# A change to a kernel

A Trainium2 kernel in raw Bass. Each change is traced through the code before it is run; then its result is given, and at the end why.

## The inputs

From the reference program:

~~~python
D_MODEL = 1024
BATCH = 1
SEQ = 256
DEPTH = 1
DEC_BATCH = 1
DEC_SEQ = 1024
PAST_LEN = 128
N_ATT_HEADS = 16
N_KV_GROUPS = 4
ATT_HEAD_DIM = D_MODEL // N_ATT_HEADS
ATT_WIDTH = N_ATT_HEADS * ATT_HEAD_DIM
KV_WIDTH = N_KV_GROUPS * ATT_HEAD_DIM
WINDOW = 128
BLOCK = 128
N_MLSTM_HEADS = 4
MLSTM_WIDTH = D_MODEL
MLSTM_HEAD_DIM = MLSTM_WIDTH // N_MLSTM_HEADS
CHUNK = 128
FORGET_BIAS = 3.0
D_FF = 2816
CONV_WIDTH = 3
EPS = 1e-6
SPLIT_SIZES = (ATT_WIDTH, KV_WIDTH, KV_WIDTH,
               MLSTM_WIDTH, MLSTM_WIDTH, MLSTM_WIDTH, MLSTM_WIDTH,
               2 * N_MLSTM_HEADS, 2 * N_MLSTM_HEADS, 2 * D_MODEL)
IN_WIDTH = int(sum(SPLIT_SIZES))
SPLIT_POINTS = tuple(int(c) for c in np.cumsum(SPLIT_SIZES)[:-1])
kernel_name = "hybrid_bidir_mlstm_swa_encoder"
F32 = jnp.float32
_drawn_inputs = setup_inputs
def setup_inputs(seed: int = 0) -> dict:
    key = jax.random.key(seed)
    ks = jax.random.split(key, 20)
    nrm = lambda k, shape, s: jax.random.normal(k, shape, F32) * s
    gain = lambda k, n: 1.0 + nrm(k, (DEPTH, n), 0.05)
    return {
        "x_prompt": nrm(ks[0], (BATCH, SEQ, D_MODEL), 1.0),
        "x_sample": nrm(ks[1], (DEC_BATCH, DEC_SEQ, D_MODEL), 1.0),
        "pre_mix_norm": gain(ks[2], D_MODEL),
        "w_in": nrm(ks[3], (DEPTH, D_MODEL, IN_WIDTH), D_MODEL ** -0.5),
        "b_in": nrm(ks[4], (DEPTH, IN_WIDTH), 0.02),
        "attn_sink": nrm(ks[5], (DEPTH, N_ATT_HEADS), 0.5),
        "mlstm_norm": gain(ks[6], MLSTM_WIDTH),
        "w_att_branch": nrm(ks[7], (DEPTH, ATT_WIDTH, D_MODEL), ATT_WIDTH ** -0.5),
        "w_mlstm_branch": nrm(ks[8], (DEPTH, MLSTM_WIDTH, D_MODEL), MLSTM_WIDTH ** -0.5),
        "w_out": nrm(ks[9], (DEPTH, D_MODEL, D_MODEL), D_MODEL ** -0.5),
        "post_mix_norm": gain(ks[10], D_MODEL),
        "pre_ffn_norm": gain(ks[11], D_MODEL),
        "w_ffn_up": nrm(ks[12], (DEPTH, D_MODEL, 2 * D_FF), D_MODEL ** -0.5),
        "ffn_conv_w": nrm(ks[13], (DEPTH, CONV_WIDTH, D_FF), CONV_WIDTH ** -0.5),
        "ffn_conv_b": nrm(ks[14], (DEPTH, D_FF), 0.02),
        "w_ffn_down": nrm(ks[15], (DEPTH, D_FF, D_MODEL), D_FF ** -0.5),
        "post_ffn_norm": gain(ks[16], D_MODEL),
    }
def setup_inputs(seed=0):
    import zlib
    import numpy as np
    out = dict(_drawn_inputs(seed))
    spreads = {}
    factors = {'attn_sink': 7.523, 'ffn_conv_b': 4.97}
    for name, (base, spread) in spreads.items():
        noise = np.random.default_rng([zlib.crc32(name.encode()), seed]).standard_normal(out[name].shape)
        drawn = base * np.exp(spread * noise) if base else spread * noise
        out[name] = __import__('jax').numpy.asarray(drawn.astype(out[name].dtype))
    for name, factor in factors.items():
        out[name] = (out[name] * factor).astype(out[name].dtype)
    return out
~~~

## The kernel

This version passes the check below. Parts that the changes do not touch are left out, as marked.

~~~python
import numpy as np
import concourse.bass as bass
from concourse import mybir
F32 = mybir.dt.float32
F32R = mybir.dt.float32r
ALU = mybir.AluOpType
ACT = mybir.ActivationFunctionType
AX = mybir.AxisListType
P = 128
D = 1024
KT = D // P
SEQ_A, SEQ_B = 256, 1024
T = SEQ_A + SEQ_B
# ... lines 14 to 20 left out
FT = FF // P
# ... lines 22 to 32 left out
M_UNITS, A_UNITS = 8, 7
# ... lines 34 to 39 left out
FRONT = 6
ITEMS = FT
BOTH = FT - FRONT
RING = 4
U_ITEM, U_DOWN = 2 * FRONT, 2 * FRONT + 2 * ITEMS
HT = FT // 2
PAIRS = KT // 2
BT = (T - SEQ_A) // 2
HALF = BT // 2
SUBS = [*range(FRONT // 2, HT), *range(FRONT // 2)]
SLICES = [(0, 3), (3, 6), (6, 9), (9, HT)]
DRING = 6
STEPS = PAIRS * len(SLICES)
U_END = U_DOWN + 2 * STEPS
S_POS = {"S2": 0, "S4": 1, "S3": 2, "S1": 3}
# ... lines 55 to 57 left out
AREA_1 = [(0, 3, 0), (3, 6, 11), (6, 8, 14), (8, HT, 3)]
AREA_2 = [(0, 3, 17), (3, 6, 22), (6, 8, 28), (8, HT, 25)]
SIDE_PIECES = [("fA", 0, 1, 0), ("fA", 1, 3, 1), ("B11", 0, 1, 11), ("B11", 1, 3, 12), ("B21", 0, 1, 14),
               ("B21", 1, 3, 15), ("fA", 3, 6, 3), ("B11", 3, 6, 17), ("B21", 3, 6, 22), ("fA", 6, 8, 6),
               ("fA", 8, HT, 8), ("B11", 6, 7, 28), ("B11", 7, 8, 25), ("B21", 6, 7, 29), ("B21", 7, 8, 20),
               ("B11", 8, HT, 30), ("B21", 8, 10, 26), ("B21", 10, HT, 21)]
N_FIRST = len(SIDE_PIECES)
for _n, (_, _name) in enumerate(DOWN):
    SIDE_PIECES += [(_name, *_p) for _p in (AREA_2 if _n in (1, 3) else AREA_1)]
# ... lines 67 to 82 stand in the diff
SQUARES = [("A", p) for p in range(PAIRS)] + [("C11", p) for p in range(PAIRS)]
SQUARES += [("C12", p) for p in range(PAIRS)] + [("C22", p) for p in range(PAIRS)]
# ... lines 85 to 92 left out
BLOCK_OF = {"P1": "A11", "P6": "S2", "P5": "S1", "P2": "A12", "P7": "S3", "P3": "S4", "P4": "A22"}
# ... lines 94 to 169 left out
def stored(c, i):
    front = sum(t % 2 == c for t in range(FRONT))
    items = sum(c in item_chunks(n) for n in range(i + 1))
    return 16 * (2 * front + (2 if c == 0 else 1) * items)
# ... lines 174 to 185 left out
def sums_done(n, step):
    return 4 * ITEMS + 2 * (n - FIRST_SUMS) + step
# ... lines 188 to 195 left out
def stored_rounds(r):
    return 16 * r
# ... lines 198 to 227 left out
    last = [("if", 0, 2)]
# ... lines 229 to 240 left out
    last = {}
# ... lines 242 to 246 left out
        last[bank] = (eng, count[eng])
# ... lines 248 to 250 left out
    return max(i for i, (u, _) in enumerate(BRANCH) if u == p % KT) + NBR * (p // KT)
# ... lines 252 to 257 left out
def build(nc, w, wdn, xt, cols, bvo, sink, outs):
# ... lines 259 to 266 left out
    s_d = nc.dram_tensor("weight_sum_scratch", (PAIRS, P, 4 * HT * P), F32).ap()
# ... lines 268 to 271 left out
    def at(name, off, shape, dt=F32):
        return nc.alloc_sbuf_tensor_at(name, shape, dt, offset=base + off)
# ... lines 274 to 322 left out
    r_f = at("r_f", 163904, [P, T])
    r_b = at("r_b", 169024, [P, T])
    r_m = at("r_m", 174144, [P, T])
# ... lines 326 to 329 left out
    r_rst = at("r_rst", 197312, [P, T])
# ... lines 331 to 367 left out
    res_a = [at(f"res_a{h}", SLOT_AT + m * 4096, [P, PAIRS, SEQ_A]) for h, m in enumerate((6, 16))]
    res_b2 = [at(f"res_b2{h}", SLOT_AT + m * 4096, [P, PAIRS, BT]) for h, m in enumerate((20, 30))]
    res_b1 = [[at(f"res_b1_0{h}", 196608 + 4096 * h, [P, PAIRS, HALF]) for h in range(2)],
              [at(f"res_b1_1{h}", SLOT_AT + m * 4096, [P, PAIRS, HALF]) for h, m in enumerate((6, 16))]]
    sq_y = [at("sq_y0", 204800, [P, BT]), at("sq_y1", SLOT_AT + 32 * 4096, [P, BT])]
# ... lines 373 to 379 stand in the diff
    du_raw = [at(f"down_raw{n}", lo, [P, 6, P]) for n, (_, lo) in enumerate(D_AT)]
    B_AT = [(3072, 23552), (14336, 39424), (29184, 8704)]
    blk_h = [at(f"block_h{n}", h, [P, HT, P], F32R) for n, (h, _) in enumerate(B_AT)]
    blk_l = [at(f"block_l{n}", lo, [P, HT, P], F32R) for n, (_, lo) in enumerate(B_AT)]
    blk_raw = [at(f"block_raw{n}", lo, [P, HT, P]) for n, (_, lo) in enumerate(B_AT)]
    ones = at("ones", 211552, [P, P])
    ps = nc.alloc_psum_tensor("ps", [P, 8, 512], F32)
    def sem(name):
        return nc.alloc_semaphore(name)
    s_unit = [sem(f"unit_landed{k}") for k in range(SLOTS)]
    s_split = sem("unit_split")
# ... lines 391 to 403 left out
    s_wh = sem("unit_hi_by_scalar")
# ... lines 405 to 407 left out
    s_bvo = sem("bias_vo_landed")
# ... lines 409 to 419 stand in the diff
    p_w = sem("inter_rows_stored")
# ... lines 421 to 494 left out
    s_f = [sem("f_stored0"), sem("f_stored1")]
    fr_b12 = sem("front_last_use_of_b12")
    w_sum = sem("w_sums")
# ... lines 498 to 503 left out
    d_lo = sem("side_piece_lo")
# ... lines 505 to 511 stand in the diff
    s_out = sem("out_stored")
# ... lines 513 to 523 left out
    def side_tile(name, u, part):
        _, a, b, m = SIDE_PIECES[PIECE_OF[(name, u)][0]]
        return slots[(m, b - a)][:, u - a, part]
    def load_token_round(eng, m, r):
        for k in range(2):
            src = f_d[2 * SUBS[m] + k, :, SEQ_A:T].rearrange("p (h r t) -> p h r t", h=2, r=2)
            eng.dma_start(stage[:, 2 * k:2 * k + 2], src[:, :, r]).then_inc(s_tl, 16)
    def store_token_round(eng, m, r):
        eng.dma_start(t_d[m, r].rearrange("p (k t) -> p k t", k=4), stage[:]).then_inc(s_tst, 16)
# ... lines 533 to 591 left out
        return sum(updates(d, n) for n in range(i + 1))
# ... lines 593 to 601 left out
    with ctx_block as block:
        @block.sync
        def _(sp):
# ... lines 605 to 644 left out
            m_first = [lambda k=k: load(lambda hh: m_unit(0, k), 0) for k in range(M_UNITS)]
# ... lines 646 to 652 left out
            load_x(2)
            sp.dma_start(bias_vo[:], bvo[0:1, :].to_broadcast([P, 2 * DH])).then_inc(s_bvo, 16)
# ... lines 655 to 667 stand in the diff
            for q, rows in ((0, r_li), (1, r_f), (2, r_m), (3, r_b)):
                for d in range(2):
# ... lines 670 to 804 left out
            def load_down(d):
# ... lines 806 to 810 left out
                sp.dma_start(du_raw[d % DRING][:, 0:2 * (b - a)].rearrange("p k c -> p (k c)"),
                             wdn[p, 1 - top, :, 2 * a * P:2 * b * P]).then_inc(s_unit[d % SLOTS], 16)
# ... lines 813 to 817 left out
            def store_first(t, buf, n):
                sp.wait_ge(c_f, n + 1)
                sp.dma_start(f_d[t, :, 0:256], cv[buf][:, 0:256]).then_inc(s_f[buf], 16)
                sp.dma_start(f_d[t, :, 256:F0], cv[buf][:, 257:F0 + 1]).then_inc(s_f[buf], 16)
            def store_f(i):
                for c in item_chunks(i):
                    if c == 0:
                        store_first(item_tile(i), 0, conv_of(i, 0))
                    else:
                        sp.wait_ge(c_f, conv_of(i, 1) + 1)
                        sp.dma_start(f_d[item_tile(i), :, F0:T], cv[1][:, 0:F1]).then_inc(s_f[1], 16)
            def load_piece(n):
# ... lines 830 to 839 left out
                if name in T_POS:
                    at_pos = slice(HALF * T_POS[name], HALF * T_POS[name] + HALF)
                    for r in range(2):
                        sp.dma_start(slots_raw[(m, b - a)][:, :, 1, HALF * r:HALF * r + HALF],
# ... lines 844 to 846 left out
                t0 = SEQ_A + BT * (name == "B22")
# ... lines 848 to 876 stand in the diff
                name = DOWN[q][0]
                if bl > 2:
                    sp.wait_ge(s_used, ffn_used(U_END + bl - 3))
                src, parts, pos = (wdn[p, 1], 2, 1) if name == "A22" else (s_d[p], 4, S_POS[name])
                for a, b, n in ((0, 9, 3), (9, HT, 2)):
                    sp.dma_start(blk_raw[bl % 3][:, a:b].rearrange("p (s k) c -> p s (k c)", k=n),
# ... lines 883 to 912 left out
            for i in range(ITEMS):
                if i:
                    store_f(i - 1)
                if i == BOTH:
                    sp.wait_ge(s_f[0], stored(0, BOTH - 1))
                    sp.wait_ge(s_f[1], stored(1, -1))
# ... lines 919 to 947 left out
            store_f(ITEMS - 1)
            sp.wait_ge(s_f[1], stored(1, ITEMS - 1))
# ... lines 950 to 952 left out
            for n in range(4, STEPS):
                load_down(2 * n)
                load_down(2 * n + 1)
            sp.wait_ge(s_tst, stored_rounds(len(ROUNDS) + len(ROUNDS_LATE)))
            sp.wait_ge(s_used, ffn_used(U_DOWN + 2 * STEPS - 7))
# ... lines 958 to 964 stand in the diff
            sp.wait_ge(s_used, ffn_used(U_DOWN + 2 * STEPS - 2))
# ... lines 966 to 968 left out
            sp.wait_ge(s_used, ffn_used(U_DOWN + 2 * STEPS - 1))
# ... lines 970 to 999 left out
        def _(pool):
# ... lines 1001 to 1012 left out
            def take(unit_of, h):
# ... lines 1014 to 1022 left out
                last.then_inc(s_split, 1)
# ... lines 1024 to 1029 left out
            def take_rest(n):
# ... lines 1031 to 1035 left out
                last.then_inc(s_split, 1)
            def take_low(n):
                pool.wait_ge(s_wh, n)
# ... lines 1039 to 1042 left out
                last.then_inc(s_split, 1)
# ... lines 1044 to 1049 left out
            nc.gpsimd.tensor_tensor(unit_h[:, 0, :, low], unit_raw[:, 0, :, low], unit_h[:, 0, :, low].bitcast(F32),
                                    ALU.subtract).then_inc(s_split, 1)
# ... lines 1052 to 1123 left out
            def unit_lo(j, kts=KT):
                slot = ffn_slot(j)
                pool.wait_ge(s_wh, M_UNITS + (j if j < U_ITEM else j - 2 * ITEMS) + 1)
# ... lines 1127 to 1131 left out
                last.then_inc(s_split, 1)
# ... lines 1133 to 1148 left out
            def item_lo(i):
                for n, name in enumerate(BLOCKS if i else BLOCKS_FIRST):
                    if i >= BOTH and n == 0:
                        continue
                    if n < 2:
                        pool.wait_ge(w_sum, 4 * i + 3)
                    if name == "S2":
                        pool.wait_ge(w_sum, 4 * i + 4)
# ... lines 1157 to 1181 left out
            for i in range(ITEMS):
                item_lo(i)
            for d in range(2 * STEPS):
                a, b = slice_of(d // 2)
                pool.wait_ge(s_wh, M_UNITS + U_DOWN + d - 2 * ITEMS + 1)
                if d // 2 >= FIRST_SUMS:
                    pool.wait_ge(w_sum, sums_done(d // 2, 1 + d % 2))
                for k in range(0, 2 * (b - a), 2):
                    last = nc.gpsimd.tensor_tensor(du_l[d % DRING][:, k:k + 2], du_raw[d % DRING][:, k:k + 2],
                                                   du_h[d % DRING][:, k:k + 2].bitcast(F32), ALU.subtract)
# ... lines 1192 to 1203 stand in the diff
            for c in range(2):
                for n, k in enumerate(POOL_ADDS):
# ... lines 1206 to 1208 left out
        def unit_hi_ffn(act, j):
            if j < U_ITEM or U_DOWN <= j < U_END:
# ... lines 1211 to 1213 left out
                nc.scalar.activation(unit_h[:, slot, 0:k], unit_raw[:, slot, 0:k], ACT.Identity).then_inc(s_wh, 1)
        def halves_act(act):
# ... lines 1216 to 1260 left out
            def sums_hi(c, name):
                act.wait_ge(t_add, 2 * SIDE_SUMS.index((c, name)) + 2)
# ... lines 1263 to 1266 left out
            def second_hi(name):
                act.wait_ge(n_h2, KT + (4 if name == "B11" else KT))
                act.wait_ge(s_x1, 16 * KT)
                for q in (0, 2):
                    nc.scalar.activation(cmb[1][:, PART[name][0], q:q + 2], cmb_raw[1][:, RAW[name], q:q + 2],
                                         ACT.Identity).then_inc(t_hi, 1)
# ... lines 1273 to 1277 left out
            def gelu(n, buf, width):
                act.wait_ge(c_cv, n + 1)
                nc.scalar.activation(cv[buf][:, 0:width], cv[buf][:, 0:width], ACT.Gelu_apprx_tanh).then_inc(c_ge, 1)
            def front_a(t):
# ... lines 1282 to 1284 left out
                if t > 1:
                    act.wait_ge(c_cv, t - 1)
                    act.wait_ge(s_f[t % 2], 32 * (t // 2))
# ... lines 1288 to 1370 left out
            def item_hi(i, names):
                for name in names:
# ... lines 1373 to 1375 left out
                    else:
                        act.wait_ge(w_sum, 4 * i + {"S1": 1, "S3": 3, "S2": 2, "A12": 2, "S4": 4}[name])
                    hi, lo, raw = block_of(i, name)
                    nc.scalar.activation(hi, raw, ACT.Identity).then_inc(w_hi, 1)
# ... lines 1380 to 1382 left out
            def down_hi(d):
                a, b = slice_of(d // 2)
                act.wait_ge(s_unit[d % SLOTS], down_landed(d))
                nc.scalar.activation(du_h[d % DRING][:, 0:2 * (b - a)], du_raw[d % DRING][:, 0:2 * (b - a)], ACT.Identity
                                     ).then_inc(s_wh, 1)
            def piece_hi(n):
                _, a, b, m = SIDE_PIECES[n]
                k, landed = piece_landed(n)
                act.wait_ge(s_fl[k], landed)
                nc.scalar.activation(slots[(m, b - a)][:, :, 0], slots_raw[(m, b - a)][:, :, 1], ACT.Identity).then_inc(t_hi, 1)
# ... lines 1393 to 1398 left out
            for i in range(ITEMS):
# ... lines 1400 to 1433 left out
                for c in cs:
                    act.wait_ge(g_dve, item_dve(i, 2, c))
                    act.wait_ge(s_f[c], stored(c, i - 1))
                    middle_tap(conv_of(i, c), item_tile(i), c, (1, 3)[c], (W0, F1)[c])
                if i + 1 < ITEMS:
                    item_hi(i + 1, BLOCKS[6:])
                if i == ITEMS - 1:
                    down_hi(2)
                if BOTH <= i < ITEMS - 1:
# ... lines 1443 to 1448 stand in the diff
                stat = stat_of(g)
# ... lines 1450 to 1464 left out
                nc.scalar.activation(dst, src, ACT.Square).then_inc(q_sq[2], 1)
# ... lines 1466 to 1475 stand in the diff
                if p == 0:
                    act.wait_ge(c_f, conv_of(ITEMS - 1, 1) + 1)
                    act.wait_ge(s_f[1], stored(1, ITEMS - 1))
                nc.scalar.activation(k0[:, p], ps[:, bank + 4], ACT.Copy)
                nc.scalar.activation(ya[:, PAIRS + p], ps[:, bank + 2, 0:SEQ_A], ACT.Copy)
                nc.scalar.activation(ya[:, p], ps[:, bank, 0:SEQ_A], ACT.Copy).then_inc(g_act, 1)
# ... lines 1482 to 1506 stand in the diff
                    block_hi(0)
# ... lines 1508 to 1510 left out
                elif n == STEPS - 1:
                    block_hi(1)
                    piece_hi(N_FIRST + 6)
# ... lines 1514 to 1519 stand in the diff
            sides_at = {0: (7,), 5: (8, 9), 6: (10, 11), 9: (12, 13), 10: (14, 15), 13: (16, 17), 14: (18, 19)}
# ... lines 1521 to 1544 left out
        def _(act):
# ... lines 1546 to 1561 left out
            def x_hi(c):
                a, b = CHUNKS[c]
                for k in range(KT):
                    act.wait_ge(s_xn, c * KT + k + 1)
                    nc.scalar.activation(ht_h[:, k, a:b], xs[:, k, a:b], ACT.Identity).then_inc(s_xh, 1)
            def unit_hi(n):
                act.wait_ge(s_unit[n % SLOTS], 16 * (n // SLOTS + 1))
                nc.scalar.activation(unit_h[:, n % SLOTS], unit_raw[:, n % SLOTS], ACT.Identity).then_inc(s_wh, 1)
# ... lines 1570 to 1619 left out
            evac_m(2, 0)
            unit_hi(5)
# ... lines 1622 to 1628 stand in the diff
            evac_m(8, 0)
            unit_hi(8)
# ... lines 1631 to 1776 left out
            def evac_pt(j, h):
                act.wait_ge(a_t, lin(lambda k: NB * k + j + 1, h))
                for n in range(len(kblocks(j))):
                    nc.scalar.activation(prob_h[:, n], ps[:, TURN_BANK[n], :], ACT.Identity).then_inc(a_pt, 1)
            def split_keys(h):
                act.drain()
                act.wait_ge(a_avt, lin(lambda k: k + 1, h))
                nc.scalar.activation(kk_h[:, 0:SEQ_A], kk_t[:, 0:SEQ_A], ACT.Identity).then_inc(a_kh, 1)
            def split_other_keys():
                nc.scalar.activation(kk_h[:, SEQ_A:T], kk_t[:, SEQ_A:T], ACT.Identity).then_inc(a_kh, 1)
# ... lines 1787 to 1811 left out
            def ym_hi(c):
# ... lines 1813 to 1815 left out
                for k in range(KT):
                    nc.scalar.activation(yh[:, k, a:b], y_c[min(c, 1)][:, k], ACT.Identity).then_inc(b_hi, 1)
            def ya_hi(c):
# ... lines 1819 to 1821 left out
                for k in range(KT):
                    nc.scalar.activation(yh[:, k, a:b], y_c[c][:, k], ACT.Identity).then_inc(b_hi, 1)
# ... lines 1824 to 1890 left out
        def _(dve):
# ... lines 1892 to 1928 left out
            for c, (a, b) in enumerate(CHUNKS):
# ... lines 1930 to 1940 left out
                for k in range(KT + 1):
                    if k < KT:
                        V.scalar_tensor_tensor(xs[:, k, a:b], xs[:, k, a:b], colt[:, C_PRE + k:C_PRE + k + 1],
                                               ps[:, 2 + c, 0:b - a], ALU.mult, ALU.mult).then_inc(s_xn, 1)
# ... lines 1945 to 1951 left out
            V.memset(r_f[0:36], 0.0)
# ... lines 1953 to 1959 stand in the diff
            V.memset(r_rst[32:36].rearrange("p (c t) -> p c t", t=P)[:, :, P - 1:P], 0.0)
# ... lines 1961 to 1967 stand in the diff
            V.tensor_tensor_scan(r_b[0:4], r_rst[0:4], r_f[0:4], 0.0, ALU.mult, ALU.add)
            V.tensor_tensor_scan(r_b[32:36][:, ::-1], r_rst[32:36][:, ::-1], r_f[32:36][:, ::-1], 0.0,
                                 ALU.mult, ALU.add)
            for n, (a, b) in enumerate(((0, SEQ_A), (SEQ_A, T))):
                V.tensor_tensor_scan(r_m[0:4, a:b], r_f[0:4, a:b], r_li[0:4, a:b], 0.0, ALU.add, ALU.max)
                evac_vo(n, 0)
                V.tensor_tensor_scan(r_m[32:36, a:b][:, ::-1], r_f[32:36, a:b][:, ::-1],
                                     r_li[32:36, a:b][:, ::-1], 0.0, ALU.add, ALU.max)
            dve.drain()
            mch = r_m[:, :].rearrange("p (c t) -> p c t", t=P)
# ... lines 1978 to 1991 left out
            V.tensor_tensor(r_f[0:36].rearrange("p (c t) -> p c t", t=P), uch[0:36],
                            r_mp[0:36].unsqueeze(2).to_broadcast([36, NB, P]), ALU.add)
# ... lines 1994 to 2000 stand in the diff
                    V.tensor_copy(tokcol[:], ps[:, 2, 0:320].rearrange("p (q r) -> p q r", q=4)).then_inc(p_tc, 1)
                evac_vo(blk, 0)
            def weights(i, h):
# ... lines 2004 to 2007 left out
                V.tensor_tensor(ex[i % 2][:], ex[i % 2][:], kept, ALU.mult).then_inc(m_a, 1)
# ... lines 2009 to 2243 left out
            def h2_value(c, k):
# ... lines 2245 to 2248 left out
                V.scalar_tensor_tensor(out, x1[c][:, k].rearrange("p (s t) -> p s t", s=2),
                                       colt[:, C_PREFFN + k:C_PREFFN + k + 1],
                                       rs[c].rearrange("p (s t) -> p s t", s=2), ALU.mult, ALU.mult).then_inc(n_h2, 1)
# ... lines 2252 to 2292 left out
            def outer_taps(n, t, buf, at_a, width):
# ... lines 2294 to 2298 left out
                V.scalar_tensor_tensor(out, a_s[buf][:, at_a + 1:at_a + 1 + width],
                                       colt[:, C_CW + 2 * FT + t:C_CW + 2 * FT + t + 1], out,
                                       ALU.mult, ALU.add).then_inc(c_cv, 1)
            def gated_first(n, buf, g0, g1):
# ... lines 2303 to 2306 left out
                V.tensor_tensor(f[:, 321:640], f[:, 321:640], g1[:, 0:319], ALU.mult).then_inc(c_f, 1)
# ... lines 2308 to 2313 left out
            def block_sums(i):
# ... lines 2315 to 2322 left out
                V.tensor_tensor(x_raw[0][:], a21, a22, ALU.add).then_inc(w_sum, 1)
                dve.drain()
                V.tensor_tensor(x_raw[1][:], x_raw[0][:], a11, ALU.subtract).then_inc(w_sum, 1)
                V.tensor_tensor(a21, a11, a21, ALU.subtract).then_inc(w_sum, 1)
            def last_block_sum(i):
# ... lines 2328 to 2330 left out
                V.tensor_tensor(x_raw[2][:], block_of(i, "A12")[2], x_raw[1][:], ALU.subtract).then_inc(w_sum, 1)
# ... lines 2332 to 2415 left out
            def piece_lo(n):
                _, a, b, m = SIDE_PIECES[n]
# ... lines 2418 to 2425 stand in the diff
                    V.tensor_tensor(x22, x21, x22, ALU.add)
                    V.tensor_tensor(x21, x11, x21, ALU.subtract)
                    dve.drain()
                    V.tensor_tensor(x11, x22, x11, ALU.subtract)
                    dve.drain()
                    V.tensor_tensor(x12, x12, x11, ALU.subtract).then_inc(v_ts, 1)
                else:
                    V.tensor_tensor(x11, x12, x11, ALU.subtract)
                    V.tensor_tensor(x12, x22, x12, ALU.subtract)
                    dve.drain()
                    V.tensor_tensor(x22, x22, x11, ALU.subtract)
                    dve.drain()
                    V.tensor_tensor(x21, x21, x22, ALU.subtract).then_inc(v_ts, 1)
            def weight_sums(n):
                a, b = slice_of(n)
                ns = b - a
                bottom, top = du_raw[2 * n % DRING], du_raw[(2 * n + 1) % DRING]
# ... lines 2443 to 2454 stand in the diff
            def first_block_lo(i):
# ... lines 2456 to 2458 left out
            for i in range(ITEMS):
# ... lines 2460 to 2465 left out
                if i == ITEMS - 1:
# ... lines 2467 to 2471 left out
                if i + 1 < ITEMS:
                    block_sums(i + 1)
# ... lines 2474 to 2480 stand in the diff
                    second_sums_lo("T4")
# ... lines 2482 to 2495 left out
                if i + 1 < ITEMS:
                    last_block_sum(i + 1)
                for n in PIECES_LONE.get(i - BOTH, ()) if i < ITEMS - 1 else PIECES_LAST[1]:
                    piece_lo(n)
# ... lines 2500 to 2506 stand in the diff
                dve.drain()
                for c in cs:
# ... lines 2509 to 2511 left out
                    else:
                        dve.wait_ge(c_ge, n + 1)
                        f = cv[1]
                        V.tensor_tensor(f[:, 0:319], f[:, 0:319], kept_of(i, 0, 1)[:, 3:322], ALU.mult)
                        V.tensor_tensor(f[:, 319:641], f[:, 319:641], kept_of(i, 2, 1), ALU.mult).then_inc(c_f, 1)
            def add_square_y(q):
                dve.wait_ge(q_sq[2], SQUARES.index(q) + 1)
# ... lines 2519 to 2531 left out
            def c11_pair(p):
                dve.wait_ge(s_used, ffn_used(U_DOWN + 2 * len(SLICES) * (p + 1) - 1))
# ... lines 2534 to 2539 left out
            for n in range(STEPS):
                if n == 0:
                    for k in range(9, 15):
# ... lines 2543 to 2554 stand in the diff
                q, p = divmod(bl, PAIRS)
                if bl == 0:
# ... lines 2557 to 2579 left out
                dve.wait_ge(s_used, ffn_used(U_END + bl))
# ... lines 2581 to 2594 left out
            def last_part(n):
# ... lines 2596 to 2598 left out
                V.tensor_tensor(out, ps[:, LAST_BANK[(p, c)], 0:HALF], out, ALU.add).then_inc(g_dve, 1)
# ... lines 2600 to 2614 left out
        def _(pe):
# ... lines 2616 to 2635 left out
            def unit_group(kind, u, c, h, shift=0, before=None):
# ... lines 2637 to 2641 left out
                if c == 0:
                    pe.wait_ge(s_split, lin(lambda k: unit(k + shift, u) + 1, h))
# ... lines 2644 to 2646 left out
            def vo_group(blk, h, shift=0):
# ... lines 2648 to 2651 left out
                if blk == 0 and h + shift == 0:
                    pe.wait_ge(s_wh, M_UNITS)
# ... lines 2654 to 2656 left out
                    pe.wait_ge(s_split, m_unit(0, 7) + 1)
# ... lines 2658 to 2661 left out
                if blk == 0:
                    pe.wait_ge(s_split, lin(lambda k: m_unit(k + shift, 7) + 1, h))
# ... lines 2664 to 2673 left out
            def if_group(c):
                a, b = CHUNKS[c]
                if c == 0:
                    pe.wait_ge(s_split, 1)
# ... lines 2678 to 2681 left out
                for g in BESIDE_IF[c]:
                    pe.wait_ge(s_split, m_unit(0, g // 3) + 1)
# ... lines 2684 to 2854 left out
            def branch_m(n):
# ... lines 2856 to 2859 left out
                if c < 2:
                    pe.wait_ge(s_split, U_B + B_MB + u + 1)
# ... lines 2862 to 2869 left out
            def branch_a(n):
                u, c = BRANCH[n]
                a, b = CHUNKS[c]
                if c < 2:
                    pe.wait_ge(s_split, U_B + B_AB + u + 1)
# ... lines 2875 to 2923 left out
            for c in range(2):
                for k in range(KT):
# ... lines 2926 to 2934 left out
                    pe.wait_ge(s_split, U_B + B_OUT[c] + k + 1)
# ... lines 2936 to 2945 left out
            def unit_ready(j):
                pe.wait_ge(s_split, U_B + B_UP0 + ffn_used(j) - 2 * KT)
# ... lines 2948 to 2976 left out
            for t in range(FRONT):
# ... lines 2978 to 3001 left out
                elif t < FRONT - 1:
                    pe.wait_ge(s_split, U_B + B_UP0 + 2 * t + 2)
# ... lines 3004 to 3025 left out
            def side_ready(name, c):
                part = SIDE_OF[name]
                if part[0] == "B":
                    if c:
                        if part == "B11":
                            pe.wait_ge(v_lo, 1)
                        else:
                            pe.wait_ge(n_bl, 5 + ("B22", "B21").index(part) + 1)
                    return
                if c:
                    pe.wait_ge(v_lo, 1 + ("T2", "T1", "T3", "T4").index(part) + 1)
                elif part == "T3":
                    pe.wait_ge(n_bl, 5)
                else:
                    pe.wait_ge(n_hl, KT + ("T2", "T1", "T4").index(part) + 1)
            def product(i, name, c):
# ... lines 3042 to 3044 left out
                wh, wl, _ = block_of(i, BLOCK_OF[name])
# ... lines 3046 to 3051 left out
            for i in range(ITEMS):
                for name in products_of(i):
                    if i >= BOTH and name == "P1":
                        pe.wait_ge(v_lo, 5 + i - BOTH + 1)
                    else:
                        pe.wait_ge(w_lo, pairs_split(U_ITEM) + 7 * i - max(i - BOTH, 0) + (BLOCKS if i else BLOCKS_FIRST).index(BLOCK_OF[name])
# ... lines 3058 to 3080 left out
            for n in range(STEPS):
                p = n // len(SLICES)
                if n == 0:
                    pe.wait_ge(g_act, item_act(BOTH - 1, 2, 0))
                    pe.wait_ge(g_dve, item_dve(BOTH - 1, 3, 0))
                elif n == len(SLICES):
                    pe.wait_ge(g_act, item_act(ITEMS - 1, 2, 1))
                    pe.wait_ge(g_dve, item_dve(ITEMS - 1, 3, 1))
# ... lines 3089 to 3093 left out
                unit_ready(jb)
# ... lines 3095 to 3097 left out
                unit_ready(jt)
# ... lines 3099 to 3101 left out
                slice_tiles(n, jt, 0, ps[:, bank + 4], "B11", None, True, True)
                slice_tiles(n, jt, 1, ps[:, bank + 6], "B21", None, True, True).then_inc(s_used, 1)
# ... lines 3104 to 3111 stand in the diff
                                 side_tile(name, u, 1)[:, cols], first and u == 0, u == HT - 1)
                return ins
            def sum_y(acc, out, cols):
                for n, (a, b) in enumerate(cols):
                    ins = mm(out, ones[:], acc[:, a:b], start=n == 0, stop=n == len(cols) - 1)
                ins.then_inc(n_sum, 1)
            for bl in range(BLOCKS_DOWN - 2):
                q, p = divmod(bl, PAIRS)
# ... lines 3120 to 3143 left out
            for n in range(4):
# ... lines 3145 to 3149 left out
                down_block(BLOCKS_DOWN - PAIRS + p, ps[:, LAST_BANK[(p, c)], 0:HALF], True,
                           slice(HALF * c, HALF * c + HALF)).then_inc(s_used, 1)
# ... lines 3152 to 3248 left out
~~~

## The check

Each version is built for the chip and then run in the instruction-level simulator with its race detector on. The run must end, and the outputs must be finite and agree with the reference within bounds. A version can fail by a data race, a semaphore race, a deadlock, NaN or inf, wrong values, a read of memory that it has not written, or a refusal by the build. The simulator fills memory that was never written with NaN and refuses most reads of bytes that still belong to an earlier tile.

## Change 1, to the kernel above

~~~diff
--- before.py
+++ after.py
@@ -67,16 +67,21 @@
 PIECE_OF = {(_name, _u): (_i, _s + _u - _a) for _i, (_name, _a, _b, _s) in enumerate(SIDE_PIECES)
             for _u in range(_a, _b)}
 PIECE_SEMS = 3
-ROUNDS_AT = {(1, 0): ("S", 0, 2), (1, 1): ("S", 2, 3), (2, 0): ("S", 3, 5), (3, 1): ("S", 5, 6), (4, 0): ("S", 6, 8),
-             (5, 1): ("S", 8, 9)}
+ROUNDS_AT = {}
 for _m in range(BOTH // 2 - 1):
     ROUNDS_AT[(2 * _m + 2, 1)] = ("T", _m, 0)
     ROUNDS_AT[(2 * _m + 3, 0)] = ("T", _m, 1)
+_weights = [("S", p, a, min(a + 2, b)) for p in range(2) for a0, b in SLICES for a in range(a0, b, 2)]
+for _key in sorted((i, k) for i in range(1, BOTH) for k in range(2)):
+    if _key not in ROUNDS_AT and _weights:
+        ROUNDS_AT[_key] = _weights.pop(0)
+assert not _weights
 ROUND_KEYS = sorted(ROUNDS_AT)
 ROUNDS = [ROUNDS_AT[_k] for _k in ROUND_KEYS]
 ROUNDS_LATE = [("T", m, r) for m in range(BOTH // 2 - 1, HT) for r in range(2)]
-LATE_FIRST = 2
-FIRST_SUMS = 3
+LATE_FIRST = 1
+FIRST_SUMS = 2 * len(SLICES)
+PARTS = [(0, 6), (6, HT)]
 PIECES_LONE = {0: (0,), 1: (1,), 2: (2,), 3: (3,), 4: (4,)}
 PIECES_LAST = ((5,), (6,))
 LOADS_LONE = ((0, 1), (2, 3), (4, 5), (6,), ())
@@ -373,7 +378,7 @@
     acc_y = {"A": at("acc_a", 206976, [P, BT]), "B2": at("acc_b2", 209024, [P, BT]),
              "B1": at("acc_b1", SLOT_AT + 32 * 4096 + 2048, [P, BT])}
     stage = at("stage", 206976, [P, 4, 2 * P])
-    s_stage = {n: at(f"s_stage{n}", 35840, [P, 4, n * P]) for n in (2, 3)}
+    s_stage = {(n, k): at(f"s_stage{n}_{k}", 35840 + 3072 * k, [P, 2, n * P]) for n in (2, 3) for k in range(2)}
     D_AT = [(12288, 32768), (0, 20480), (3072, 23552), (6144, 26624), (9216, 29696), (15360, 41984)]
     du_h = [at(f"down_h{n}", h, [P, 6, P], F32R) for n, (h, _) in enumerate(D_AT)]
     du_l = [at(f"down_l{n}", lo, [P, 6, P], F32R) for n, (_, lo) in enumerate(D_AT)]
@@ -409,11 +414,9 @@
     s_os = [sem("o_stored0"), sem("o_stored1")]
     s_gs = [sem("gate_stored0"), sem("gate_stored1")]
     s_gd = [sem(f"late_gate_stored{k}") for k in range(3)]
-    p_z = sem("rows_zeroed")
+    p_row = sem("rows_zeroed_abs_args")
     p_in = sem("rows_split")
-    p_abs = sem("abs_f")
     p_ln = sem("softplus")
-    p_args = sem("row_args")
     p_out = sem("rows_stored")
     p_80 = sem("rows80_landed")
     p_exp = sem("rows80_exp")
@@ -505,7 +508,7 @@
     s_tl = sem("stage_landed")
     v_ts = sem("stage_sums")
     s_tst = sem("stage_stored")
-    s_sst = sem("weight_sums_stored")
+    s_sst = [sem("weight_sums_s1_s3_stored"), sem("weight_sums_s2_s4_stored")]
     e_y = sem("e_out_ready")
     e_yn = sem("e_normed_for_pool")
     e_yp = sem("e_out_ready_pool")
@@ -655,13 +658,13 @@
             m_first[4]()
             m_first[5]()
             sp.wait_ge(ev_dve, GROUPS[("if", 0, 2)][3])
-            sp.wait_ge(p_z, 1)
+            sp.wait_ge(p_row, 1)
             for d in range(2):
                 sp.dma_start(r_li[32 * d:32 * d + 4, :], r_if[4 * d:4 * d + 4, :]).then_inc(p_in, 16)
                 sp.dma_start(r_f[32 * d:32 * d + 4, :], r_if[8 + 4 * d:12 + 4 * d, :]).then_inc(p_in, 16)
             for k in range(6, M_UNITS):
                 m_first[k]()
-            sp.wait_ge(p_args, 1)
+            sp.wait_ge(p_row, 3)
             for d in range(2):
                 sp.dma_start(uw_d.rearrange("(r c) q t -> r q c t", c=NB)[4 * d:4 * d + 4, 0],
                              r_u[32 * d:32 * d + 4, :].rearrange("p (c t) -> p c t", t=P)).then_inc(p_out, 16)
@@ -848,29 +851,31 @@
                 src = f_d[first:2 * SUBS[b - 1] + 2:2, :, t0:t0 + BT]
                 sp.dma_start(slots_raw[(m, b - a)][:, :, 1], src.rearrange("u p t -> p u t")).then_inc(s_fl[k], 16)
             def load_round(r):
-                kind, a, b = ROUNDS[r]
+                kind, n, a = ROUNDS[r][:3]
                 if r == 0:
                     sp.wait_ge(q_acc[1], 2 * (KT - 1))
                 else:
                     sp.wait_ge(s_tst, stored_rounds(r))
                 if kind == "T":
                     for c in range(2):
-                        sp.wait_ge(s_f[c], stored(c, 2 * a + 1))
-                    load_token_round(sp, a, b)
+                        sp.wait_ge(s_f[c], stored(c, 2 * n + 1))
+                    load_token_round(sp, n, a)
                     return
+                b = ROUNDS[r][3]
                 a0, b0 = slice_around(a)
                 for k in range(2):
                     sp.dma_start(stage[:, 2 * k:2 * k + 2, 0:(b - a) * P],
-                                 wdn[0, k, :, 2 * a0 * P:2 * b0 * P].rearrange("p (b c) -> p b c", b=2)
+                                 wdn[n, k, :, 2 * a0 * P:2 * b0 * P].rearrange("p (b c) -> p b c", b=2)
                                  [:, :, (a - a0) * P:(b - a0) * P]).then_inc(s_tl, 16)
             def store_round(r):
-                kind, a, b = ROUNDS[r]
+                kind, n, a = ROUNDS[r][:3]
                 sp.wait_ge(v_ts, r + 1)
                 if kind == "T":
-                    store_token_round(sp, a, b)
+                    store_token_round(sp, n, a)
                     return
+                b = ROUNDS[r][3]
                 a0, b0 = slice_around(a)
-                sp.dma_start(s_d[0, :, 4 * a0 * P:4 * b0 * P].rearrange("p (q c) -> p q c", q=4)
+                sp.dma_start(s_d[n, :, 4 * a0 * P:4 * b0 * P].rearrange("p (q c) -> p q c", q=4)
                              [:, :, (a - a0) * P:(b - a0) * P], stage[:, :, 0:(b - a) * P]).then_inc(s_tst, 16)
             def load_block(bl):
                 q, p = divmod(bl, PAIRS)
@@ -958,7 +963,8 @@
             for n in range(N_FIRST, N_FIRST + 3):
                 load_piece(n)
             sp.wait_ge(s_used, ffn_used(U_DOWN + 2 * STEPS - 5))
-            sp.wait_ge(s_sst, 16 * (STEPS - FIRST_SUMS))
+            for k in range(2):
+                sp.wait_ge(s_sst[k], 16 * (STEPS - FIRST_SUMS))
             load_block(0)
             for n in range(N_FIRST + 3, N_FIRST + 6):
                 load_piece(n)
@@ -1192,12 +1198,13 @@
                 last.then_inc(s_split, 1)
             for bl in range(BLOCKS_DOWN):
                 n = bl % 3
-                pool.wait_ge(s_wh, M_UNITS + U_END + bl - 2 * ITEMS + 1)
-                for a in range(0, HT, 2):
-                    b = min(a + 2, HT)
-                    last = nc.gpsimd.tensor_tensor(blk_l[n][:, a:b], blk_raw[n][:, a:b], blk_h[n][:, a:b].bitcast(F32),
-                                                   ALU.subtract)
-                last.then_inc(s_split, 1)
+                for k, (a0, b0) in enumerate(PARTS):
+                    pool.wait_ge(s_wh, M_UNITS + U_END + 2 * bl + k - 2 * ITEMS + 1)
+                    for a in range(a0, b0, 2):
+                        b = min(a + 2, b0)
+                        last = nc.gpsimd.tensor_tensor(blk_l[n][:, a:b], blk_raw[n][:, a:b],
+                                                       blk_h[n][:, a:b].bitcast(F32), ALU.subtract)
+                    last.then_inc(s_split, 1)
             for k in range(PAIRS, KT):
                 pool.wait_ge(e_yn, k - PAIRS + 1)
                 nc.gpsimd.tensor_tensor(y_of(1, k), y_of(1, k), res_of(1, k), ALU.add).then_inc(e_yp, 1)
@@ -1443,6 +1450,7 @@
                     keep_p1(i + 1)
                 for c in cs:
                     gelu(conv_of(i, c), c, (W0, F1)[c])
+            down_hi(3)
             nc.scalar.preload_act_table_set("natural_log_exp_and_others")
             def rstd_down(g):
                 act.wait_ge(n_sum, 5 + g)
@@ -1466,10 +1474,10 @@
             def block_hi(bl):
                 n = bl % 3
                 act.wait_ge(s_unit[n], block_landed(bl))
-                nc.scalar.activation(blk_h[n][:], blk_raw[n][:], ACT.Identity).then_inc(s_wh, 1)
+                for a, b in PARTS:
+                    nc.scalar.activation(blk_h[n][:, a:b], blk_raw[n][:, a:b], ACT.Identity).then_inc(s_wh, 1)
             piece_hi(7)
             piece_hi(8)
-            down_hi(3)
             def keep_pair(p):
                 bank = p % 2
                 act.wait_ge(s_used, ffn_used(U_DOWN + 2 * len(SLICES) * (p + 1) - 1))
@@ -1482,25 +1490,18 @@
             late = {0: range(9, 15), 1: range(15, N_FIRST), 13: range(N_FIRST, N_FIRST + 3)}
             def store_sums(n):
                 p, (a, b) = n // len(SLICES), slice_of(n)
-                act.wait_ge(w_sum, sums_done(n, 2))
-                act.dma_start(s_d[p, :, 4 * a * P:4 * b * P], s_stage[b - a][:].rearrange("p q c -> p (q c)")
-                              ).then_inc(s_sst, 16)
+                for k in range(2):
+                    act.wait_ge(w_sum, sums_done(n, k + 1))
+                    q = 2 - 2 * k
+                    act.dma_start(s_d[p, :, 4 * a * P + q * (b - a) * P:4 * a * P + (q + 2) * (b - a) * P],
+                                  s_stage[(b - a, 1 - k)][:].rearrange("p q c -> p (q c)")).then_inc(s_sst[k], 16)
             for n in range(STEPS):
                 r = n - LATE_FIRST
                 if n and n % len(SLICES) == 0:
                     keep_pair(n // len(SLICES) - 1)
-                if 0 <= r < len(ROUNDS_LATE):
-                    act.wait_ge(v_ts, len(ROUNDS) + r + 1)
-                    store_token_round(act, *ROUNDS_LATE[r][1:])
                 if n + 2 < STEPS:
                     down_hi(2 * (n + 2))
                     down_hi(2 * (n + 2) + 1)
-                if 0 <= r + 1 < len(ROUNDS_LATE):
-                    m = ROUNDS_LATE[r + 1][1]
-                    act.wait_ge(s_tst, stored_rounds(len(ROUNDS) + r + 1))
-                    for c in range(2):
-                        act.wait_ge(s_f[c], stored(c, 2 * m + 1))
-                    load_token_round(act, *ROUNDS_LATE[r + 1][1:])
                 if FIRST_SUMS <= n + 2 < STEPS:
                     store_sums(n + 2)
                 if n == STEPS - 2:
@@ -1514,6 +1515,15 @@
                 else:
                     for k in late.get(n, ()):
                         piece_hi(k)
+                if 0 <= r < len(ROUNDS_LATE):
+                    act.wait_ge(v_ts, len(ROUNDS) + r + 1)
+                    store_token_round(act, *ROUNDS_LATE[r][1:])
+                if 0 <= r + 1 < len(ROUNDS_LATE):
+                    m = ROUNDS_LATE[r + 1][1]
+                    act.wait_ge(s_tst, stored_rounds(len(ROUNDS) + r + 1))
+                    for c in range(2):
+                        act.wait_ge(s_f[c], stored(c, 2 * m + 1))
+                    load_token_round(act, *ROUNDS_LATE[r + 1][1:])
             keep_pair(PAIRS - 1)
             act.drain()
             act.wait_ge(s_tst, stored_rounds(len(ROUNDS) + len(ROUNDS_LATE)))
@@ -1622,7 +1632,7 @@
             unit_hi(6)
             evac_m(5, 0)
             unit_hi(7)
-            act.wait_ge(p_abs, 1)
+            act.wait_ge(p_row, 2)
             nc.scalar.activation(r_b[0:36], r_b[0:36], ACT.Exp, scale=-1.0)
             act.drain()
             nc.scalar.activation(r_b[0:36], r_b[0:36], ACT.Ln, bias=1.0).then_inc(p_ln, 1)
@@ -1953,7 +1963,7 @@
             V.memset(r_m[0:36], 0.0)
             V.memset(r_mp[0:36], 0.0)
             dve.drain()
-            V.memset(r_rst[0:36], 1.0).then_inc(p_z, 1)
+            V.memset(r_rst[0:36], 1.0).then_inc(p_row, 1)
             if_sum(2)
             dve.drain()
             V.memset(r_rst[0:4].rearrange("p (c t) -> p c t", t=P)[:, :, 0:1], 0.0)
@@ -1961,7 +1971,7 @@
             dve.wait_ge(p_in, 64)
             V.tensor_scalar(r_f[0:36], r_f[0:36], FORGET_BIAS, None, ALU.add)
             dve.drain()
-            V.scalar_tensor_tensor(r_b[0:36], r_f[0:36], -1.0, r_f[0:36], ALU.mult, ALU.max).then_inc(p_abs, 1)
+            V.scalar_tensor_tensor(r_b[0:36], r_f[0:36], -1.0, r_f[0:36], ALU.mult, ALU.max).then_inc(p_row, 1)
             dve.wait_ge(p_ln, 1)
             V.scalar_tensor_tensor(r_f[0:36], r_f[0:36], 0.0, r_b[0:36], ALU.min, ALU.subtract)
             dve.drain()
@@ -1994,7 +2004,7 @@
             V.tensor_tensor(r_b[0:36].rearrange("p (c t) -> p c t", t=P),
                             r_li[0:36].rearrange("p (c t) -> p c t", t=P),
                             ulast[0:36].unsqueeze(2).to_broadcast([36, NB, P]), ALU.add)
-            V.tensor_scalar(r_m[0:36], r_m[0:36], -1.0, None, ALU.mult).then_inc(p_args, 1)
+            V.tensor_scalar(r_m[0:36], r_m[0:36], -1.0, None, ALU.mult).then_inc(p_row, 1)
             for blk in range(3, NB):
                 if blk == COLS_AT:
                     dve.wait_ge(p_col, 1)
@@ -2418,8 +2428,9 @@
                 dve.wait_ge(t_hi, piece_hi_done(n))
                 V.tensor_tensor(slots[(m, b - a)][:, :, 1], slots_raw[(m, b - a)][:, :, 1],
                                 slots[(m, b - a)][:, :, 0].bitcast(F32), ALU.subtract).then_inc(d_lo, 1)
-            def stage_sums(kind, a, b, n):
-                width = (b - a) * P if kind == "S" else HALF
+            def stage_sums(r, n):
+                kind = r[0]
+                width = (r[3] - r[2]) * P if kind == "S" else HALF
                 dve.wait_ge(s_tl, 32 * n)
                 x11, x12, x21, x22 = (stage[:, k, 0:width] for k in range(4))
                 if kind == "S":
@@ -2443,12 +2454,15 @@
                 for d in (2 * n, 2 * n + 1):
                     dve.wait_ge(s_unit[d % SLOTS], down_landed(d))
                 if n > FIRST_SUMS:
-                    dve.wait_ge(s_sst, 16 * (n - FIRST_SUMS))
+                    dve.wait_ge(s_sst[0], 16 * (n - FIRST_SUMS))
                 def at_pos(name):
-                    return s_stage[ns][:, S_POS[name]].rearrange("p (k c) -> p k c", c=P)
+                    half, q = divmod(S_POS[name], 2)
+                    return s_stage[(ns, half)][:, q].rearrange("p (k c) -> p k c", c=P)
                 V.tensor_tensor(at_pos("S1"), bottom[:, 0:ns], bottom[:, ns:2 * ns], ALU.add)
                 V.tensor_tensor(at_pos("S3"), top[:, 0:ns], bottom[:, 0:ns], ALU.subtract).then_inc(w_sum, 1)
                 dve.drain()
+                if n > FIRST_SUMS:
+                    dve.wait_ge(s_sst[1], 16 * (n - FIRST_SUMS))
                 V.tensor_tensor(at_pos("S2"), at_pos("S1"), top[:, 0:ns], ALU.subtract)
                 dve.drain()
                 V.tensor_tensor(at_pos("S4"), top[:, ns:2 * ns], at_pos("S2"), ALU.subtract).then_inc(w_sum, 1)
@@ -2474,7 +2488,7 @@
                     if i + 1 >= BOTH:
                         first_block_lo(i + 1)
                 if (i, 0) in ROUNDS_AT:
-                    stage_sums(*ROUNDS_AT[(i, 0)], ROUND_KEYS.index((i, 0)) + 1)
+                    stage_sums(ROUNDS_AT[(i, 0)], ROUND_KEYS.index((i, 0)) + 1)
                 if i == 0:
                     first_sums_lo("T4")
                     front_f(5)
@@ -2500,7 +2514,7 @@
                 for c in cs:
                     outer_taps(conv_of(i, c), item_tile(i), c, (1, 3)[c], (W0, F1)[c])
                 if (i, 1) in ROUNDS_AT:
-                    stage_sums(*ROUNDS_AT[(i, 1)], ROUND_KEYS.index((i, 1)) + 1)
+                    stage_sums(ROUNDS_AT[(i, 1)], ROUND_KEYS.index((i, 1)) + 1)
                 for c in cs:
                     dve.wait_ge(g_done, product_done(i, "P4", c))
                     V.tensor_tensor(kept_of(i, 0, c), ps[:, BANK_OF["P4"] + c, 0:SIDE[c]], kept_of(i, 0, c), ALU.add).then_inc(g_dve, 1)
@@ -2543,12 +2557,12 @@
                         piece_lo(k)
                 if n and n % len(SLICES) == 0:
                     c11_pair(n // len(SLICES) - 1)
-                if 0 <= n - LATE_FIRST < len(ROUNDS_LATE):
-                    stage_sums(*ROUNDS_LATE[n - LATE_FIRST], len(ROUNDS) + n - LATE_FIRST + 1)
                 if FIRST_SUMS <= n + 2 < STEPS:
                     weight_sums(n + 2)
                 for k in late.get(n, ()):
                     piece_lo(k)
+                if 0 <= n - LATE_FIRST < len(ROUNDS_LATE):
+                    stage_sums(ROUNDS_LATE[n - LATE_FIRST], len(ROUNDS) + n - LATE_FIRST + 1)
             c11_pair(PAIRS - 1)
             sides_at = {0: (7,), 5: (8, 9), 6: (10, 11), 9: (12, 13), 10: (14, 15), 13: (16, 17), 14: (18, 19)}
             for bl in range(BLOCKS_DOWN - 2):
@@ -3104,8 +3118,10 @@
             def down_block(bl, out, first, cols=slice(0, BT)):
                 n = bl % 3
                 name = DOWN[bl // PAIRS][1]
-                unit_ready(U_END + bl)
                 for u in range(HT):
+                    for k in range(2):
+                        if u == PARTS[k][0]:
+                            unit_ready(U_END + 2 * bl + k)
                     if bl % PAIRS == 0:
                         side_piece(name, u)
                     ins = triple(out, blk_h[n][:, u], blk_l[n][:, u], side_tile(name, u, 0)[:, cols],
~~~

### Trace

1. Inventory, in diff order.
- `ROUNDS_AT` now holds the T rounds plus 14 weight rounds. `LATE_FIRST` goes 2 to 1, `FIRST_SUMS` goes 3 to 8, and `PARTS` is new.
- `s_stage` becomes two half buffers per width.
- `p_z`, `p_abs` and `p_args` become one `p_row`. `s_sst` becomes two semaphores.
- `load_round` and `store_round` take the pair index from the tuple.
- SP waits on both `s_sst`.
- Pool splits each down block in two parts with two `s_split` increments.
- `down_hi(3)` moves up on ScalarE.
- `block_hi` makes two activations with two `s_wh` increments.
- `store_sums` issues two DMAs.
- Late token rounds move to the end of each step on ScalarE and VectorE.
- `stage_sums` takes the tuple, and `weight_sums` writes halves.
- `down_block` waits at u = 0 and u = 6.

2. Constants: FT is 2816/128 = 22, so BOTH = 16, HT = 11, STEPS = 16. The T keys for m = 0..6 are (2,1),(3,0),...,(14,1),(15,0), which is 14 keys. Keys with i in 1..15 number 30, so 16 are free. Per pair the weight rounds are (0,2),(2,3),(3,5),(5,6),(6,8),(8,9),(9,11), seven in all, so 14 for p = 0 and 1. They take (1,0),(1,1),(2,0),(3,1),(4,0),(5,1),(6,0),...,(13,1). `assert not _weights` holds. The first six keys and ranges are the old ones. All eight slices of pairs 0 and 1 are covered, matching `FIRST_SUMS = 2 * len(SLICES)`.

3. Does a weight round write what `weight_sums` would have written? For a = 10 there is no round of its own: (9,11) covers both tiles. `wdn[n, k, :, 2 * a0 * P:2 * b0 * P]` with b=2 gives halves of (b0-a0)*P columns. Stage slots 0,1 are `wdn[n,0]` and 2,3 are `wdn[n,1]`. The sums leave S1 = x21+x22 in slot 3, S3 = x11-x21 in slot 2, S2 in slot 0 and S4 in slot 1. That is `S_POS`. In `weight_sums`, `bottom` is `wdn[p,1]` and `top` is `wdn[p,0]`, with the same formulas. Width is at most 2P = 256, the stage's last dimension. Values agree.

4. Round accounting. `ROUNDS` has 28 entries. Each loads with two DMAs of 16 on `s_tl`, and `dve.wait_ge(s_tl, 32 * n)` waits for both. `load_round` waits `s_tst` at 16*r, so one round owns `stage` at a time. `ROUND_KEYS.index` numbers the VectorE trips in sorted key order, the order of the loop. For a T key such as (6,1), the load needs `stored(c, 5)`; `store_f(5)` is issued at the start of SP's trip 6. An S round at (6,0) directly before (6,1) repeats the pattern at (2,0),(2,1). SP's calls of `load_round` stand in omitted lines and cannot be checked.

5. Half buffers. For n = 3, half 0 is 35840..38912 and half 1 is 38912..41984; for n = 2 they are 35840..37888 and 38912..40960. All lie within the old 6144 bytes, between `down_l0`, ending at 35840, and `down_l5` at 41984. `divmod(S_POS, 2)` puts S2,S4 in half 0 and S3,S1 in half 1. `store_sums` with k = 0 waits step 1, takes q = 2 and stores `s_stage[(b - a, 1)]`, which is S3,S1 at positions 2,3. With k = 1 it takes q = 0 and half 0. The DRAM columns are right.

6. Can a half be overwritten while its store runs? At n = 9 VectorE waits `s_sst[0]` at 16 before S1,S3, and `s_sst[1]` at 16 before S2,S4. Each store on one semaphore starts only after sums that waited for the preceding store's full 16, so two stores never share a count in flight. S2 reads S1 while the store also reads it: two reads. The next S1 write follows S2's `dve.drain()`. The last n = 15 brings both to 128 = 16*(16-8), SP's wait. `block_l1` begins at 39424 and overlaps half 1. `load_block(0)`, and later blocks on SP, come behind both waits, and `s_sst[1]` at 128 also implies S2's read has finished.

7. The raw pieces are overwritten by Pool's `du_l` at the same address. Pool for d//2 >= 8 waits `sums_done`, 88 + 2*(n-8) + 1 or 2. S1 and S3 are the only readers of `bottom`, and step 2 ends the reads of `top`. For d//2 < 8 nobody on VectorE reads the raw any more. Closed by `if d // 2 >= FIRST_SUMS`.

8. Reordered late rounds: can ScalarE and VectorE block each other? ScalarE n = 0 loads late round 0 at its end, since r+1 = 0. At n = 1 VectorE does late pieces, then `stage_sums` of round 0; ScalarE does `piece_hi`, then the store, then the next load. At n = 6 VectorE does `weight_sums(8)` then round 5; ScalarE does `down_hi(16)`, `down_hi(17)`, `store_sums(8)`, then stores round 5. At n = 8 round 7, the eighth, ends the list. At n = 13 both run step 15's sums before pieces 18..20. The two orders match, and each VectorE wait on `s_sst` refers to a ScalarE trip one earlier. `load_down` of step n+2 recycles step n-1's buffers, so ScalarE waits only on earlier PE work. No cycle among printed lines.

9. Does loading late round 0 one step earlier harm `stage`? The wait is `stored_rounds(28)`, all earlier rounds out. The m = 7 load waits `stored(c, 15)`, m = 10 waits `stored(c, 21)`, all valid items. `acc_a` and `acc_b2` share the bytes; ScalarE's final `s_tst` wait after `keep_pair(PAIRS - 1)` remains.

10. `p_row`. VectorE alone increments it: `r_rst` memset 1, abs 2, args 3. SP waits 1 then 3, ScalarE waits 2. Each threshold belongs to one instruction in one strict FIFO queue, so no other increment meets it early. The waits keep their old meaning.

11. Split blocks. ScalarE's increments for block bl are 2bl and 2bl+1; Pool waits `M_UNITS + U_END + 2 * bl + k - 2 * ITEMS + 1`. bl = 0 gives the two next after d = 31; bl = 1 gives +3,+4. Part 0 covers tiles 0..5, part 1 covers 6..10 in steps 6-8, 8-10, 10-11. PE waits `unit_ready(U_END + 2 * bl + k)` at u = 0 and u = 6, before that tile's `triple`. Pool's two `s_split` increments per block match if `ffn_used` counts one per index there; its body is left out, though `unit_ready` and the printed `s_used` waits use it so. `s_used` per block is unchanged, so waits on `ffn_used(U_END + bl)` keep theirs. Both parts read the block only after `block_landed(bl)`.

12. `down_hi(3)` moved ahead of `piece_hi(7)` and `(8)`. Its order among `s_wh` increments remains 0,1,2,3. It waits `s_unit` for `load_down(3)` and writes 6144..9216. Might the last item's products still read those bytes? The guard would be in SP's omitted waits ahead of the call of `load_down`; `down_hi` itself printed no other wait before either, and `piece_hi(7)` carries only an `s_fl` wait. Could the load in turn need `piece_hi(7)`? No printed line says so; ScalarE has by then finished all item work, gelu included. The printed lines show no fault.

13. Weighing. No count, address or order that can be checked disagrees. The riskiest new access is the split `s_stage` reuse, closed by `dve.wait_ge(s_sst[1], 16 * (n - FIRST_SUMS))` together with the earlier wait on `s_sst[0]`. The remaining doubt is the earlier `down_hi(3)`, a possible race at 6144, and the hidden `ffn_used`. The forecast is a pass.

Verdict before the run: it passes the check (chance of passing: 84 in 100).

### Result

The version passed the check. It also gave the right result on a Trainium2 chip.

## Why change 1 passed

A near version failed with a data race:

~~~text
RaceCondition: Single-core race (core 0)
WRITE(s_stage2_216) without proper synchronization with prior op READ(s_stage3_217) that updates weight_sums_s2_s4_stored to 48, but this WRITE only waited on weight_sums_s2_s4_stored >= 32. The prior op is SDMA packets on HWDGE queue of Activation (qActDynamicHW) engines 0,1,2,3,4,5,6,7,8,9,10,11,12,13,14,15 (#197 on engine 0).
[cut]
~~~

From that version to this one:

~~~diff
--- before.py
+++ after.py
@@ -379,5 +379,5 @@
              "B1": at("acc_b1", SLOT_AT + 32 * 4096 + 2048, [P, BT])}
     stage = at("stage", 206976, [P, 4, 2 * P])
-    s_stage = {n: at(f"s_stage{n}", 35840, [P, 4, n * P]) for n in (2, 3)}
+    s_stage = {(n, k): at(f"s_stage{n}_{k}", 35840 + 3072 * k, [P, 2, n * P]) for n in (2, 3) for k in range(2)}
     D_AT = [(12288, 32768), (0, 20480), (3072, 23552), (6144, 26624), (9216, 29696), (15360, 41984)]
     du_h = [at(f"down_h{n}", h, [P, 6, P], F32R) for n, (h, _) in enumerate(D_AT)]
@@ -1495,5 +1495,5 @@
                     q = 2 - 2 * k
                     act.dma_start(s_d[p, :, 4 * a * P + q * (b - a) * P:4 * a * P + (q + 2) * (b - a) * P],
-                                  s_stage[b - a][:, q:q + 2].rearrange("p q c -> p (q c)")).then_inc(s_sst[k], 16)
+                                  s_stage[(b - a, 1 - k)][:].rearrange("p q c -> p (q c)")).then_inc(s_sst[k], 16)
             for n in range(STEPS):
                 r = n - LATE_FIRST
@@ -2457,5 +2457,6 @@
                     dve.wait_ge(s_sst[0], 16 * (n - FIRST_SUMS))
                 def at_pos(name):
-                    return s_stage[ns][:, S_POS[name]].rearrange("p (k c) -> p k c", c=P)
+                    half, q = divmod(S_POS[name], 2)
+                    return s_stage[(ns, half)][:, q].rearrange("p (k c) -> p k c", c=P)
                 V.tensor_tensor(at_pos("S1"), bottom[:, 0:ns], bottom[:, ns:2 * ns], ALU.add)
                 V.tensor_tensor(at_pos("S3"), top[:, 0:ns], bottom[:, 0:ns], ALU.subtract).then_inc(w_sum, 1)
~~~

The riskiest place is the reuse of `s_stage` by slices of different width. In `weight_sums`, S1 and S3 are written after a wait on `s_sst[0]` alone; `s_sst[1]` is awaited only before S2 and S4.

That split is safe only if S1 and S3 never touch bytes that an S2/S4 store reads, at either width. The line that keeps it so is `at(f"s_stage{n}_{k}", 35840 + 3072 * k, ...)`: half 0 stays within 35840..38912 and half 1 starts at 38912 for n = 2 and n = 3 alike.

The near version packed four positions from 35840 by width. At width 3, S4 lay at 37376..38912. At width 2, S3 lay at 37888..38912, inside it.

With trips counted by the argument `n` of `weight_sums`, the message fits trip 11, the width-2 slice after trip 10's width 3. Trip 10's S2/S4 store raises `weight_sums_s2_s4_stored` to 48. When trip 11 writes S3, only trip 10's wait, 16*(10-8) = 32, has passed. The message names the tiles, the semaphore and both values; that the write is S3 is recounted from the code.

The trace in hindsight. The forecast was right. Steps 5 and 6 decided it: step 5's intervals keep each half apart at both widths, and step 6 ties each half to its own semaphore. Steps 4, 11 and 12 rested partly on left-out lines: SP's calls of `load_round`, the body of `ffn_used`, and SP's waits ahead of `load_down`. The run settles those doubts for the simulator, including the earlier `down_hi(3)` at 6144..9216. The chip's right result is reported separately.

To carry over. When one completion semaphore over a staging buffer is split in two, compute the byte range each semaphore guards for every tile width placed at that address, and check that no write guarded by one reaches bytes that a store counted by the other still reads.
